# A change to a kernel

A Trainium2 kernel in raw Bass. Each change is traced through the code before it is run; then its result is given, and at the end why.

## The inputs

From the reference program:

~~~python
D_MODEL = 1024
BATCH = 1
SEQ = 512
DEPTH = 2
CHUNK = 64
Q_BLOCK = 128
HEAD_DIM = 64
N_HEADS_DIFF = 4
DIFF_V_DIM = 2 * HEAD_DIM
N_HEADS_SB = 8
N_HEADS_FOX = 8
W_DIFF = N_HEADS_DIFF * DIFF_V_DIM
W_SB = N_HEADS_SB * HEAD_DIM
W_FOX = N_HEADS_FOX * HEAD_DIM
D_MIX = W_DIFF + W_SB + W_FOX
ROT_DIM = HEAD_DIM // 4
ROPE_THETA = 500000.0
NORM_EPS = 1e-6
IN_SPLITS = [W_DIFF, W_DIFF, W_DIFF, W_DIFF,
             W_SB, W_SB, W_SB, W_SB,
             W_FOX, W_FOX, W_FOX, W_FOX,
             N_HEADS_FOX]
D_IN = sum(IN_SPLITS)
DEPTH_2 = 1
D_RNN = 1024
N_LRU_BLOCKS = 16
LRU_BLOCK = D_RNN // N_LRU_BLOCKS
CONV_WIDTH = 4
LRU_C = 8.0
ATTN_GROUPS = ((128, 1), (512, 4), (2048, 16))
N_GROUPS = len(ATTN_GROUPS)
HEADS_PER_GROUP = 4
HEAD_DIM_2 = 128
ATTN_WIDTH = N_GROUPS * HEADS_PER_GROUP * HEAD_DIM_2
ATTN_OUT_WIDTH = HEADS_PER_GROUP * HEAD_DIM_2
ROPE_DIM = HEAD_DIM_2 // 4
N_BRANCHES = 2
D_FF = ((8 * D_MODEL // 3 + 255) // 256) * 256
EPS = 1e-6
def setup_inputs(seed=0):
    out = dict(first_inputs(seed))
    for name, value in second_inputs(seed + 1).items():
        if name != "x":
            out[name + "_2"] = value
    return out
def setup_inputs(seed=0):
    import zlib
    import numpy as np
    out = dict(_drawn_inputs(seed))
    spreads = {}
    factors = {'diff_subln': 2.907,
     'pre_mix_norm_2': 3.445,
     'b_rg_2': 38.574,
     'b_ig_2': 27.355,
     'post_mix_norm_2': 5.13,
     'pre_ffn_norm_2': 12.353,
     'post_ffn_norm_2': 55.121,
     'conv_b_2': 4.478}
    for name, (base, spread) in spreads.items():
        noise = np.random.default_rng([zlib.crc32(name.encode()), seed]).standard_normal(out[name].shape)
        drawn = base * np.exp(spread * noise) if base else spread * noise
        out[name] = __import__('jax').numpy.asarray(drawn.astype(out[name].dtype))
    for name, factor in factors.items():
        out[name] = (out[name] * factor).astype(out[name].dtype)
    return out
~~~

## The kernel

This version passes the check below. Parts that the changes do not touch are left out, as marked.

~~~python
import math
import numpy as np
import concourse.bass as bass
from concourse import mybir
S, D, P = 512, 1024, 128
TT, DC = S // P, D // P
DEPTH, HD = 2, 64
KINDS = ("diff", "sb", "fox")
ROT1, ROT2 = 16, 32
H2, G2 = 4, 3
D_FF = 2816
FC = D_FF // P
NEG = -1e30
EPS = 1e-6
BC = 2
COLS = 512
RING = 4
LAM_INIT = [0.8 - 0.6 * math.exp(-0.3 * l) for l in range(DEPTH)]
HEADS_AT = {"diff": (10, 13, 16, 18), "sb": (11, 13, 16, 18), "fox": (12, 14, 16, 18), "dil": (8, 13, 17, 18)}
ATT_STEPS = 19
NORM_CHUNKS = (range(DC // 2), range(DC // 2, DC))
S0, S1, BT, BO = 4, 5, 6, 7
MASKS = ("causal", "strict", "chunk", "prev", "mod4d", "mod4", "mod16d", "mod16")
def plan():
    groups, steps, blocks = [], [], []
    def dense(tag, rows, orient, **more):
        g = dict(tag=tag, n=rows // BC, orient=orient, index=len(groups), first=len(blocks), **more)
        groups.append(g)
        out = []
        for k in range(g["n"]):
            out.append(("block", len(blocks), len(groups) - 1, k, (0, 1, 2, 3)))
            blocks.append((len(groups) - 1, k))
        out.append(("drain", len(groups) - 1))
        return out
    def weave(segments, others):
# ... lines 36 to 48 left out
    def tile_by_tile(dense_steps):
        *rest, one, two, drain = dense_steps
        return rest + [blk[:4] + ((j,),) for j in range(4) for blk in (one, two)] + [drain]
    def attention(l, kind):
        return [("att", l, kind, n, part) for n in range(ATT_STEPS) for part in range(2)]
    def project(tag, l, ki, m=0):
        turn = KINDS[ki] == "diff" and tag == "qk"
        out = dense(tag, DC, "tok" if turn or tag == "v" else "feat", l=l, kind=KINDS[ki], ki=ki, m=m)
        return out + ([("rope", len(groups) - 1)] if turn else [])
    def output(l, ki):
        return [st for m in range(2) for st in dense("o", 4, "tok", l=l, kind=KINDS[ki], ki=ki, m=m)]
    for l in range(DEPTH):
# ... lines 61 to 66 left out
        for ki, kind in enumerate(KINDS):
            more = ki + 1 < len(KINDS)
            done = 2 * HEADS_AT[kind][0]
            if ki == 0:
                parts = [(project("g", l, 0) + project("v", l, 1), done)]
            else:
                parts = [(output(l, ki - 1) + project("qk", l, ki, 1), 15), (project("g", l, ki), done)]
            ahead = project("qk", l, ki + 1, 0) if more else []
            parts.append((ahead + (project("v", l, 2) if ki == 1 else []), 2 * ATT_STEPS))
            steps += weave(parts, attention(l, kind))
        steps.append(("xback", l))
        steps += tile_by_tile(output(l, len(KINDS) - 1))
        steps.append(("post", l))
    steps.append(("norm", 2))
# ... lines 81 to 86 left out
    first_mix = dense("mix", DC, "feat", m=0, which=0)
    steps += weave(parts + [(first_mix[:2], len(lru))], lru) + first_mix[2:]
    steps += dense("mix", DC, "feat", m=1, which=0)
    steps.append(("angles",))
    for g in range(G2):
        for tag in ("q2", "k2"):
            steps += dense(tag, DC, "tok", g=g)
            steps += [("rope", len(groups) - 1)]
        steps += dense("v2", DC, "tok", g=g)
    steps += attention(2, "dil")
# ... lines 97 to 121 left out
    maps = 0
    def take(key, bank, signal=True):
        use[key] = (bank, used[bank], full[bank] + 1 if signal else None)
        used[bank] += 1
        full[bank] += 1 if signal else 0
    marks, count = {}, {}
    def mark(name, key):
        count[name] = count.get(name, 0) + 1
        marks[name, key] = count[name]
# ... lines 131 to 187 left out
def unit_maps(kind):
    return range(3 if kind == "dil" else 2)
def value_maps(kind):
    return {"diff": range(1), "dil": range(3)}.get(kind, range(2))
STEPS, GROUPS, BLOCKS, USE, MARKS = plan()
NB = len(BLOCKS)
def build(nc, x, wstream, w_ff, f_bias, lam_vec, subln, gains, post_gains, masks, ident_in, sel_in, rope1, positions,
          inv_freq, conv_w, conv_b, w_gates, b_gates, lru_lambda, x_spill, out):
    f32, f32r, bf16, i32 = mybir.dt.float32, mybir.dt.float32r, mybir.dt.bfloat16, mybir.dt.int32
    ALU, ACT, AX = mybir.AluOpType, mybir.ActivationFunctionType, mybir.AxisListType
    cursor = [(nc.sbuf_base + 63) // 64 * 64]
    def at(name, shape, dt, offset=None):
        size = int(np.prod(shape[1:])) * mybir.dt.size(dt)
        if offset is None:
            offset = cursor[0]
            cursor[0] += (size + 63) // 64 * 64
        return nc.alloc_sbuf_tensor_at(name, list(shape), dt, offset=offset)
# ... lines 205 to 207 left out
    act_at = cursor[0]
    act_hl = at("act_hl", [P, DC, 2, S], f32r)
    y_ffn = at("y_ffn", [P, TT, D], f32, act_at)
    ring_at = cursor[0]
# ... lines 212 to 240 left out
    PAD = 4
# ... lines 242 to 248 left out
    cursor[0] = max(cursor[0], arena + FC * 2 * S * 4)
    mask_b = at("mask_b", [P, len(MASKS) + 1, P], bf16)
    ident = at("ident", [P, P], f32)
    sel = at("sel", [P, 8], f32)
# ... lines 253 to 278 left out
    bank = [nc.alloc_psum_tensor(f"bank{i}", [P, S], f32) for i in range(8)]
    s_high_done = nc.alloc_semaphore("high_done")
    s_low_done = nc.alloc_semaphore("low_done")
    s_block_used = nc.alloc_semaphore("block_used")
    s_consts = nc.alloc_semaphore("consts")
    s_first = nc.alloc_semaphore("first")
    s_dve_step = nc.alloc_semaphore("dve_step")
    s_act_step = nc.alloc_semaphore("act_step")
    s_rows_max = nc.alloc_semaphore("rows_max")
    s_sticks = nc.alloc_semaphore("sticks")
    s_qk_high = nc.alloc_semaphore("qk_high")
    s_v_high = nc.alloc_semaphore("v_high")
    s_p_high = nc.alloc_semaphore("p_high")
    s_soft = nc.alloc_semaphore("soft")
    s_pv_done = nc.alloc_semaphore("pv_done")
    s_rms = nc.alloc_semaphore("rms")
    s_y_high = nc.alloc_semaphore("y_high")
    s_y_low = nc.alloc_semaphore("y_low")
    x_in = [nc.alloc_semaphore(f"x_in{t}") for t in range(TT)]
    s_x_new = nc.alloc_semaphore("x_new")
    s_h_scale = nc.alloc_semaphore("h_scale")
    s_h_rows = nc.alloc_semaphore("h_rows")
    s_norm_high = nc.alloc_semaphore("norm_high")
    s_gain_in = nc.alloc_semaphore("gain_in")
    s_roped = nc.alloc_semaphore("roped")
    s_ff_split = nc.alloc_semaphore("ff_split")
    s_ff_log = nc.alloc_semaphore("ff_log")
    s_ck_ready = nc.alloc_semaphore("ck_ready")
    s_lam_dots = nc.alloc_semaphore("lam_dots")
    s_lam_exp = nc.alloc_semaphore("lam_exp")
    s_spilled = nc.alloc_semaphore("spilled")
    s_wg_in = nc.alloc_semaphore("wg_in")
    s_conv_done = nc.alloc_semaphore("conv_done")
    s_ix_done = nc.alloc_semaphore("ix_done")
    s_exp_done = nc.alloc_semaphore("exp_done")
    s_am_done = nc.alloc_semaphore("am_done")
    s_mult_done = nc.alloc_semaphore("mult_done")
    s_lru_val = nc.alloc_semaphore("lru_val")
    s_lru_high = nc.alloc_semaphore("lru_high")
    s_lru_low = nc.alloc_semaphore("lru_low")
    s_lam_log = nc.alloc_semaphore("lam_log")
    s_lam8_ready = nc.alloc_semaphore("lam8_ready")
    s_ang_ready = nc.alloc_semaphore("ang_ready")
    s_sin_done = nc.alloc_semaphore("sin_done")
    s_mix_high = nc.alloc_semaphore("mix_high")
    s_mix_low = nc.alloc_semaphore("mix_low")
    s_hid_val = nc.alloc_semaphore("hid_val")
    s_hid_high = nc.alloc_semaphore("hid_high")
    s_hid_low = nc.alloc_semaphore("hid_low")
    s_x_back = nc.alloc_semaphore("x_back")
    s_stored = nc.alloc_semaphore("stored")
    s_y_scale = nc.alloc_semaphore("y_scale")
    s_setup = nc.alloc_semaphore("setup")
    loaded = [nc.alloc_semaphore(f"loaded{i}") for i in range(RING)]
    bank_full = [nc.alloc_semaphore(f"bank_full{i}") for i in range(8)]
    bank_free = [nc.alloc_semaphore(f"bank_free{i}") for i in range(8)]
    def full(key):
        return bank_full[USE[key][0]], USE[key][2]
    def drained(key):
        return bank_free[USE[key][0]], USE[key][1] + 1
    def earlier(key):
        return bank_free[USE[key][0]], USE[key][1]
    def tile_full(g, j):
        if j < 3:
            return full(("dense", g, j))
        return s_block_used, GROUPS[g]["first"] + GROUPS[g]["n"]
    def bank_of(key):
        return bank[USE[key][0]]
    def freed(key):
        return bank_free[USE[key][0]]
    def filled(key):
        return bank_full[USE[key][0]]
    def group(tag, **m):
        return next(g for g in GROUPS if g["tag"] == tag and all(g.get(k) == v for k, v in m.items()))
    def group_drained(g):
        return [drained(("dense", g["index"], j)) for j in range(4)]
    def group_turned(g):
        return [drained(("rope", g["index"], j)) for j in range(4)]
    def geometry(kind, a, i):
        first = max(i - 1, 0) if kind == "dil" and a == 0 else 0
        return first, i + 1 - first
    def mask_of(kind, a, i, kb):
        if kind == "dil":
            if a == 0:
                return "causal" if kb == i else "prev"
            return ("mod4", "mod16")[a - 1] + ("d" if kb == i else "")
        return {"diff": "chunk", "sb": "strict", "fox": "causal"}[kind] if kb == i else None
    def row_tile(kind, n):
        return n % 4 if kind == "dil" else 3 - n % 4
    def p_slot(kind, n, a):
        return (n % 2) * (3 if kind == "dil" else 2) + a
    def operand(g):
        if g["tag"] == "o" or (g["tag"] == "mix" and g["which"] == 1):
            return y_hl
        if g["tag"] == "mix":
            return lru_hl
        return hid_hl if g["tag"] == "down" else act_hl
    LAST = [group("o", l=l, ki=len(KINDS) - 1, m=1)["index"] for l in range(DEPTH)]
    LAST += [group("o2", m=1)["index"], group("down", m=1)["index"]]
    AFTER_NORM = {("qk", 0, 0, 0): 0, ("qk", 1, 0, 0): 1, ("xr", 0, 0, 0): 2, ("ffn", 0, 0, 0): 3}
    def values_before(gi):
        n = 0
        for st in STEPS:
            if st == ("drain", gi):
                return n
            if st[0] == "att" and 0 <= st[3] - 2 < 16 and st[4] == 0:
                n += len(value_maps(st[2]))
    def prev_kind(l, kind):
        order = [(i, k) for i in range(DEPTH) for k in KINDS]
        return order[order.index((l, kind)) - 1]
    def norm_blocks(i):
        n = 0
        for st in STEPS:
            if st[:2] == ("norm", i):
                return n
            n += st[0] == "block" and st[4][-1] == 3
    def o_end(l, kind):
        order = [(i, k) for i in range(DEPTH) for k in KINDS] + [(2, "dil")]
        pl, pk = order[order.index((l, kind)) - 1]
        g = group("o", l=pl, kind=pk, m=1)
        return g["first"] + g["n"]
    def ready(pe, l, kind, m=0):
        if kind == "dil":
            for g in range(G2):
                for done_tile in group_turned(group("q2", g=g)):
                    pe.wait_ge(*done_tile)
                for done_tile in group_turned(group("k2", g=g)):
                    pe.wait_ge(*done_tile)
            return
        for done_tile in (group_turned if kind == "diff" else group_drained)(group("qk", l=l, kind=kind, m=m)):
            pe.wait_ge(*done_tile)
        if kind == "fox":
            pe.wait_ge(s_ck_ready, l + 1)
    def values_ready(pe, l, kind):
        for v in ([group("v2", g=g) for g in range(G2)] if kind == "dil" else [group("v", l=l, kind=kind)]):
            for done_tile in group_drained(v):
                pe.wait_ge(*done_tile)
    FIRST = [(ident, ident_in), (g_pre, gains)]
    CONSTS = [(mask_b, masks), (sel, sel_in), (wff, w_ff),
              (fb, f_bias), (lv, lam_vec), (sub_g, subln), (rope_1, rope1), (posi, positions),
              (invf, inv_freq), (cw, conv_w), (cb, conv_b), (bg, b_gates), (lam8[:, 0], lru_lambda)]
    def whole(t):
        return t if isinstance(t, bass.AP) else t[tuple(slice(None) for _ in t.shape)]
    with nc.Block() as block:
# ... lines 423 to 447 left out
        def _(pool):
            def low(b, slot):
                pool.wait_ge(s_high_done, b + 1)
                nc.gpsimd.tensor_tensor(
                    w_hl[:, slot, 1].rearrange("p c n -> p (c n)"), w_raw[:, slot, :],
                    w_hl[:, slot, 0].rearrange("p c n -> p (c n)").bitcast(f32),
                    ALU.subtract).then_inc(s_low_done, 1)
            with pool.Fori(0, NB // RING) as turn:
                for slot in range(RING):
                    low(turn * RING + slot, slot)
            for b in range(NB // RING * RING, NB):
                low(b, b % RING)
        @block.tensor
        def _(pe):
            def three(out_ap, hi, lo, feat, start, stop):
                (wh, wl), (ah, al) = hi, lo
                if feat:
                    pe.matmul(out_ap, wh, ah, start=start, stop=False)
                    pe.matmul(out_ap, wh, al, start=False, stop=False)
                    return pe.matmul(out_ap, wl, ah, start=False, stop=stop)
                pe.matmul(out_ap, ah, wh, start=start, stop=False)
                pe.matmul(out_ap, ah, wl, start=False, stop=False)
                return pe.matmul(out_ap, al, wh, start=False, stop=stop)
            def product(b, gi, k, tiles):
                g = GROUPS[gi]
                A, w = operand(g), w_hl[:, b % RING]
                if tiles[0] == 0:
                    last = (k + 1) * BC
                    if g["tag"] == "o":
                        pe.wait_ge(s_y_low, MARKS["y_low", (g["l"], g["kind"], last - 1)])
                    if g["tag"] == "mix":
                        if g["which"] == 0:
                            pe.wait_ge(s_lru_low, last)
                        else:
                            pe.wait_ge(*drained(("Y", 2, "dil", last - 1)))
                    if g["tag"] == "o2":
                        pe.wait_ge(s_mix_low, last)
                    if g["tag"] == "down":
                        pe.wait_ge(s_hid_low, last)
                if tiles[0] == 0 and (g["tag"], g.get("l", 0), g.get("ki", 0), g.get("m", 0)) in AFTER_NORM:
                    for c in range(k * BC, (k + 1) * BC):
                        pe.wait_ge(*drained(("norm", AFTER_NORM[g["tag"], g.get("l", 0), g.get("ki", 0), g.get("m", 0)], c)))
                if tiles[0] == 0:
                    pe.wait_ge(s_low_done, b + 1)
                for j in tiles:
                    if k == 0:
                        if earlier(("dense", gi, j))[1] > 0:
                            pe.wait_ge(*earlier(("dense", gi, j)))
                    js = slice(j * P, (j + 1) * P)
                    for cc in range(BC):
                        c, feat = k * BC + cc, g["orient"] == "feat"
                        ws, as_ = (js, slice(None)) if feat else (slice(None), js)
                        mm = three(bank[j][:, :], (w[:, 0, cc, ws], w[:, 1, cc, ws]),
                                   (A[:, c, 0, as_], A[:, c, 1, as_]), feat,
                                   start=(c == 0), stop=(c == g["n"] * BC - 1))
                    if k == g["n"] - 1 and j < 3:
                        mm.then_inc(filled(("dense", gi, j)), 1)
                if tiles[-1] == 3:
                    mm.then_inc(s_block_used, 1)
            def norm_turn(i, part):
                for c in NORM_CHUNKS[part]:
                    if earlier(("norm", i, c))[1] > 0:
                        pe.wait_ge(*earlier(("norm", i, c)))
                for t in range(TT):
                    if part == 0:
                        pe.wait_ge(s_h_rows, i * TT + t + 1)
                    for c in NORM_CHUNKS[part]:
                        tr = pe.matmul(bank_of(("norm", i, c))[:, t * P:(t + 1) * P], x_res[:, t, c * P:(c + 1) * P],
                                       diag[:, t, :], start=True, stop=True)
                        if t == TT - 1:
                            tr.then_inc(filled(("norm", i, c)), 1)
            def forget(l):
                if earlier(("ff", l))[1] > 0:
                    pe.wait_ge(*earlier(("ff", l)))
                to = bank_of(("ff", l))
                pe.wait_ge(s_ff_split, l + 1)
                for c in range(DC):
                    mm = three(to[0:8, :], (wff_hl[:, 0, c], wff_hl[:, 1, c]), (act_hl[:, c, 0, :], act_hl[:, c, 1, :]),
                               True, start=(c == 0), stop=(c == DC - 1))
                mm.then_inc(filled(("ff", l)), 1)
            def rope_turn(gi, nth):
                pe.wait_ge(s_roped, nth)
                if nth == 1:
                    pe.wait_ge(s_first, 16 * len(FIRST))
                for j in range(4):
                    if earlier(("rope", gi, j))[1] > 0:
                        pe.wait_ge(*earlier(("rope", gi, j)))
                    to = bank_of(("rope", gi, j))
                    for t in range(TT):
                        tr = pe.transpose(to[:, t * P:(t + 1) * P], tok_tmp[:, t, j * P:(j + 1) * P], ident[:, :])
                    tr.then_inc(filled(("rope", gi, j)), 1)
            def scores(l, kind, n):
                p, i = n // 4, row_tile(kind, n)
                for a in unit_maps(kind):
                    first, nb = geometry(kind, a, i)
                    if earlier(("S", l, kind, n, a))[1] > 0:
                        pe.wait_ge(*earlier(("S", l, kind, n, a)))
                    to = bank_of(("S", l, kind, n, a))
                    rows, keys = slice(i * P, (i + 1) * P), slice(first * P, (first + nb) * P)
                    if kind == "dil":
                        pe.matmul(to[:, 0:nb * P], q2[:, a * H2 + p, rows], k2[:, a * H2 + p, keys], start=True, stop=False)
                    else:
                        pe.matmul(to[:, 0:nb * P], q_dup[:, p, a, rows], k_hl[:, p, a, keys], start=True, stop=False)
                        pe.matmul(to[:, 0:nb * P], q_low[:, p, a, rows], k_hl[:, p, a, keys], start=False, stop=False)
                    if kind == "fox":
                        pe.matmul(to[:, 0:nb * P], sel_r[:, 2 * p + a:2 * p + a + 1].broadcast_to([P, P]), ck[:, 0:nb * P],
                                  start=False, stop=False)
                    masked = [kb for kb in range(first, first + nb) if mask_of(kind, a, i, kb)]
                    for kb in masked:
                        cols = slice((kb - first) * P, (kb - first + 1) * P)
                        mm = pe.matmul(to[:, cols], mask_b[:, len(MASKS), :],
                                       mask_b[:, MASKS.index(mask_of(kind, a, i, kb)), :],
                                       start=False, stop=(kb == masked[-1]))
                    mm.then_inc(filled(("S", l, kind, n, a)), 1)
            def turn(l, kind, n, a):
                _, nb = geometry(kind, a, row_tile(kind, n))
                if earlier(("T", l, kind, n, a))[1] > 0:
                    pe.wait_ge(*earlier(("T", l, kind, n, a)))
                to = bank_of(("T", l, kind, n, a))
                pe.wait_ge(*drained(("S", l, kind, n, 1 if kind == "diff" else a)))
                for kb in range(nb):
                    tr = pe.transpose(to[:, kb * P:(kb + 1) * P],
                                      probs[:, p_slot(kind, n, a), kb * P:(kb + 1) * P], ident[:, :])
                tr.then_inc(filled(("T", l, kind, n, a)), 1)
            def values(l, kind, n):
# ... lines 573 to 576 left out
                for a in value_maps(kind):
                    first, nb = geometry(kind, a, i)
                    pe.wait_ge(*drained(("T", l, kind, n, a)))
                    slot = USE["map", l, kind, n, a] % 3
                    for kb in range(nb):
# ... lines 582 to 594 left out
            def heads_turn(l, kind, p):
                if earlier(("Y", l, kind, p))[1] > 0:
                    pe.wait_ge(*earlier(("Y", l, kind, p)))
                to = bank_of(("Y", l, kind, p))
                pe.wait_ge(*drained(("O", l, kind, 4 * p + 3)))
                for i in range(TT):
                    tr = pe.transpose(to[:, i * P:(i + 1) * P], y_tok[:, p, i, :], ident[:, :])
                tr.then_inc(filled(("Y", l, kind, p)), 1)
            def gates(c):
                if c == 0:
                    pe.wait_ge(s_wg_in, 16)
                pe.wait_ge(s_conv_done, c + 1)
                for w, name in enumerate("ri"):
                    if earlier((name, c))[1] > 0:
                        pe.wait_ge(*earlier((name, c)))
                    to = bank_of((name, c))
                    pe.matmul(to[:, :], wg[:, w * DC + c, :], xc[:, c, :], start=True, stop=True)\
                        .then_inc(filled((name, c)), 1)
            ropes = 0
            for st in STEPS:
# ... lines 615 to 620 left out
                elif st[0] == "ropeturn":
                    ropes += 1
                    rope_turn(st[1], ropes)
                    if ropes == 1:
                        pe.wait_ge(s_consts, 16 * len(CONSTS))
                elif st[:2] == ("lru", "decide"):
                    gates(st[2])
# ... lines 628 to 649 left out
        def _(act):
            step = [0]
            def link(ins):
                step[0] += 1
                ins.then_inc(s_act_step, 1)
                act.wait_ge(s_act_step, step[0])
            def high(b):
                if b >= NB:
                    return
                act.wait_ge(loaded[b % RING], 16 * (b // RING + 1))
                nc.scalar.activation(w_hl[:, b % RING, 0].rearrange("p c n -> p (c n)"), w_raw[:, b % RING, :],
                                     ACT.Copy).then_inc(s_high_done, 1)
            def row_scale(src, t, at_, first=None):
                lo = 0 if first is None else D // 2
                link(nc.scalar.activation(probs[:, 0:2, :].rearrange("p a s -> p (a s)")[:, lo:D], src[:, t, lo:D],
                                          ACT.Square, accum_out=stat[:, at_ + t:at_ + t + 1]))
                link(nc.scalar.activation(stat[:, at_ + 4 + t:at_ + 5 + t], stat[:, at_ + t:at_ + t + 1], ACT.Ln,
                                          bias=eps[:, 0:1] if first is None else first, scale=1.0 / D))
                return nc.scalar.activation(stat[:, at_ + 8 + t:at_ + 9 + t], stat[:, at_ + 4 + t:at_ + 5 + t],
                                            ACT.Exp, scale=-0.5)
            def norm_row(i, t):
                if i == 0:
                    act.wait_ge(x_in[t], 16)
                else:
                    act.wait_ge(s_x_new, (i - 1) * TT + t + 1)
                row_scale(x_res, t, 0).then_inc(s_h_scale, 1)
            def norm(i):
                if i == 0:
                    act.preload_act_table_set("natural_log_exp_and_others")
                    act.wait_ge(s_setup, 1)
                    for t in range(TT):
                        norm_row(0, t)
                    act.wait_ge(s_first, 16 * len(FIRST))
                act.dma_start(g_post[:, :], post_gains[i:i + 1, :].partition_broadcast(P)).then_inc(s_gain_in, 16)
                if i > 0:
                    act.wait_ge(s_block_used, norm_blocks(i))
            def norm_high(i, part):
                for c in NORM_CHUNKS[part]:
                    act.wait_ge(*full(("norm", i, c)))
                    nc.scalar.activation(act_hl[:, c, 0, :], bank_of(("norm", i, c))[:, :], ACT.Copy,
                                         scale=g_pre[:, i, c:c + 1]).then_inc(s_norm_high, 1)
            def forget(l):
                act.wait_ge(*drained(("ff", l)))
                link(nc.scalar.activation(ff_log, ff_in, ACT.Abs))
                link(nc.scalar.activation(ff_log, ff_log, ACT.Exp, scale=-1.0))
                nc.scalar.activation(ff_log, ff_log, ACT.Ln, bias=ones[0:8, 0:1]).then_inc(s_ff_log, 1)
                act.wait_ge(s_lam_dots, l + 1)
                nc.scalar.activation(lam[:, 2:4], lam[:, 0:2], ACT.Exp).then_inc(s_lam_exp, 1)
            def drain(gi):
# ... lines 699 to 712 left out
                for j in range(4):
                    act.wait_ge(*tile_full(gi, j))
                    ps = bank[j]
                    done = freed(("dense", gi, j))
                    if tag in ("qk", "q2", "k2") and g["orient"] == "tok":
                        nc.scalar.activation(tok_tmp[:, j, :], ps[:, :], ACT.Copy).then_inc(done, 1)
                    elif tag == "qk":
                        qk_high(g, j, ps)
# ... lines 721 to 723 left out
                    elif tag == "v":
                        nc.scalar.activation(vv[:, j, :], ps[:, :], ACT.Copy).then_inc(done, 1)
                    elif tag == "v2":
                        nc.scalar.activation(v2[:, j, g["g"] * COLS:(g["g"] + 1) * COLS], ps[:, :], ACT.Copy).then_inc(done, 1)
                    elif tag == "g":
                        nc.scalar.activation(gate[:, j, :], ps[:, :], ACT.Silu).then_inc(done, 1)
                    elif tag == "xr":
                        nc.scalar.activation(xpad[:, 4 * g["m"] + j, PAD:], ps[:, :], ACT.Copy).then_inc(done, 1)
                    elif tag == "gr":
                        nc.scalar.activation(gelu[:, 4 * g["m"] + j, :], ps[:, :], ACT.Gelu_apprx_tanh).then_inc(done, 1)
                    elif tag == "gate" and g["which"] == 0:
                        if j == 0:
                            act.wait_ge(s_spilled, 32)
                        nc.scalar.activation(mix[:, 4 * g["m"] + j, :], ps[:, :], ACT.Sigmoid).then_inc(done, 1)
                    elif tag == "gate":
                        if j == 0:
                            act.wait_ge(s_pv_done, values_before(gi))
                        nc.scalar.activation(sig[:, 4 * g["m"] + j, :], ps[:, :], ACT.Sigmoid).then_inc(done, 1)
                    elif tag == "ffn" and j < 2:
                        n = 2 * g["m"] + j
                        if n - 1 > 0:
                            act.wait_ge(s_hid_val, n - 1)
                        nc.scalar.activation(probs[:, j, :], ps[:, :], ACT.Silu).then_inc(done, 1)
                    elif tag == "ffn":
                        n = 2 * g["m"] + j - 2
# ... lines 749 to 752 left out
            def qk_high(g, j, ps):
                p, heads_ = 2 * g["m"] + j // 2, (slice(0, HD), slice(HD, P))
                if j % 2 == 0:
                    if (g["l"], g["ki"]) != (0, 0):
                        act.wait_ge(*full(("S",) + prev_kind(g["l"], g["kind"]) + (4 * p + 3, 1)))
                    for a in range(2):
                        for rows in heads_:
                            ins = nc.scalar.activation(q_dup[rows, p, a, :], ps[heads_[a], :], ACT.Copy, scale=HD ** -0.5)
                else:
                    for a in range(2):
                        ins = nc.scalar.activation(k_hl[heads_[a], p, a, :], ps[heads_[a], :], ACT.Copy)
                ins.then_inc(s_qk_high, 1)
            def rope(gi):
                g = GROUPS[gi]
                for j in range(4):
                    act.wait_ge(*full(("rope", gi, j)))
                    ps = bank_of(("rope", gi, j))
                    if g["tag"] == "qk":
                        qk_high(g, j, ps)
                        continue
                    scale = {"q2": (2 * HD) ** -0.5}.get(g["tag"], 1.0)
                    dst = {"q2": q2, "k2": k2}[g["tag"]]
                    nc.scalar.activation(dst[:, g["g"] * H2 + j, :], ps[:, :], ACT.Copy, scale=scale)\
                        .then_inc(freed(("rope", gi, j)), 1)
# ... lines 777 to 796 left out
            def turned(l, kind, n, a):
                _, nb = geometry(kind, a, row_tile(kind, n))
                m = USE["map", l, kind, n, a]
                act.wait_ge(*full(("T", l, kind, n, a)))
                if m > 2:
                    act.wait_ge(s_pv_done, m - 2)
                ps = bank_of(("T", l, kind, n, a))[:, 0:nb * P]
                if kind in ("sb", "fox"):
                    nc.scalar.activation(pt_hl[:, m % 3, 0, 0:nb * P], ps, ACT.Copy).then_inc(s_p_high, 1)
                    return
                nc.scalar.activation(probs_t[:, m % 3, 0:nb * P], ps, ACT.Copy).then_inc(freed(("T", l, kind, n, a)), 1)
            def row_rms(l, n):
                act.wait_ge(s_pv_done, USE["map", l, "diff", n, 0] + 1)
                link(nc.scalar.activation(y_sq[:, :], bank[BO][:, 0:P], ACT.Square, accum_out=stat[:, 16:17]))
                link(nc.scalar.activation(stat[:, 17:18], stat[:, 16:17], ACT.Ln, bias=eps[:, 0:1], scale=1.0 / P))
                nc.scalar.activation(stat[:, 18 + n % 2:19 + n % 2], stat[:, 17:18], ACT.Exp, scale=-0.5)\
                    .then_inc(s_rms, 1)
            def heads(l, kind, p):
                if kind == "dil":
                    act.wait_ge(*full(("Y", l, kind, p)))
                    ps = bank_of(("Y", l, kind, p))
                    src = ps[:, :]
                else:
                    act.wait_ge(*drained(("Y", l, kind, p)))
                    src = y_tmp[:, :]
                if p == 0 and (l, kind) != (0, KINDS[0]):
                    act.wait_ge(s_block_used, o_end(l, kind))
                nc.scalar.activation(y_hl[:, p, 0, :], src, ACT.Copy).then_inc(s_y_high, 1)
            def lru(part, c):
# ... lines 826 to 838 left out
                elif part == "decay":
                    act.wait_ge(*drained(("r", c)))
                    if c == 0:
                        act.wait_ge(s_lam8_ready, 1)
# ... lines 843 to 852 left out
            def first_half(i):
                y = y_ffn if i == 3 else y_acc
                if i == 2:
                    act.wait_ge(s_mix_low, DC)
                    act.dma_start(x_res[:, :, :], x_spill).then_inc(s_x_back, 16)
                for t in range(TT):
                    act.wait_ge(*drained(("dense", LAST[i] - 1, t)))
                    link(nc.scalar.activation(probs[:, 0, :], y[:, t, 0:D // 2], ACT.Square,
                                              accum_out=stat[:, 40 + t:41 + t]))
                link(nc.scalar.activation(stat[:, 44:48], stat[:, 40:44], ACT.Identity, bias=eps[:, 0:1], scale=1.0 / D))
            def post(i):
                y = y_ffn if i == 3 else y_acc
                if i >= 2:
                    act.preload_act_table_set("natural_log_exp_and_others")
                for t in range(TT):
                    act.wait_ge(*drained(("dense", LAST[i], t)))
                    row_scale(y, t, 20, stat[:, 44 + t:45 + t]).then_inc(s_y_scale, 1)
                    if i < 3 and t > 0:
                        norm_row(i + 1, t - 1)
                if i < 3:
                    norm_row(i + 1, TT - 1)
            for st in STEPS:
# ... lines 875 to 877 left out
                elif st[0] == "drain":
                    drain(st[1])
                    if st[1] + 1 in LAST:
                        first_half(LAST.index(st[1] + 1))
                elif st[0] == "norm":
                    norm(st[1])
# ... lines 884 to 925 left out
                elif st[0] == "mixsplit":
                    for c in range(4 * st[1], 4 * st[1] + 4):
                        act.wait_ge(*drained(("dense", group("mix", m=st[1], which=1)["index"], c % 4)))
                        nc.scalar.activation(act_hl[:, c, 0, :], mix[:, c, :], ACT.Copy).then_inc(s_mix_high, 1)
                elif st[0] == "post":
                    post(st[1])
        @block.vector
        def _(dve):
            step = [0]
            def link(ins):
                step[0] += 1
                ins.then_inc(s_dve_step, 1)
                dve.wait_ge(s_dve_step, step[0])
            def setup():
                link(nc.vector.memset(ones[:, :], 1.0))
                link(nc.vector.memset(zero[:, :], 0.0))
                link(nc.vector.memset(ck[:, :].bitcast(f32), 0.0))
                link(nc.vector.memset(eps[:, :], EPS))
                nc.vector.memset(sums[:, :, :], 0.0).then_inc(s_setup, 1)
                dve.wait_ge(s_setup, 1)
            def setup_constants():
                dve.wait_ge(s_consts, 16 * len(CONSTS))
                link(nc.vector.tensor_copy(sel_r[:, :], sel[:, :]))
                for l in range(DEPTH):
                    link(nc.vector.tensor_scalar(sub_g[:, l:l + 1], sub_g[:, l:l + 1], 1.0 - LAM_INIT[l], None, ALU.mult))
                for a, rows in enumerate((slice(HD, P), slice(0, HD))):
                    link(nc.vector.memset(q_low[rows, :, a, :].bitcast(f32), 0.0))
            def norm_row(i, t):
                dve.wait_ge(s_h_scale, i * TT + t + 1)
                nc.vector.tensor_scalar(diag[:, t, :], ident[:, :], stat[:, 8 + t:9 + t], None, ALU.mult)\
                    .then_inc(s_h_rows, 1)
            def norm(i):
                if i == 0:
                    dve.wait_ge(s_first, 16 * len(FIRST))
                    for t in range(TT):
                        norm_row(0, t)
            def norm_low(i, part):
                for c in NORM_CHUNKS[part]:
                    dve.wait_ge(s_norm_high, i * DC + c + 1)
                    nc.vector.scalar_tensor_tensor(
                        out=act_hl[:, c, 1, :], in0=bank[4 + c % 4][:, :], scalar=g_pre[:, i, c:c + 1],
                        in1=act_hl[:, c, 0, :].bitcast(f32), op0=ALU.mult, op1=ALU.subtract)\
                        .then_inc(freed(("norm", i, c)), 1)
            def forget_weights(l):
                link(nc.vector.tensor_copy(wff_hl[:, 0], wff[:, l]))
                nc.vector.tensor_tensor(wff_hl[:, 1], wff[:, l], wff_hl[:, 0].bitcast(f32), ALU.subtract)\
                    .then_inc(s_ff_split, 1)
                prod = y_tmp[:, 0:2 * HD].rearrange("p (a d) -> p a d", a=2)
                link(nc.vector.tensor_tensor(prod, lv[:, l, 0::2, :], lv[:, l, 1::2, :], ALU.mult))
                nc.vector.tensor_reduce(lam[:, 0:2], prod, AX.X, ALU.add).then_inc(s_lam_dots, 1)
            def forget(l):
                dve.wait_ge(*full(("ff", l)))
                ps = bank_of(("ff", l))
                nc.vector.tensor_scalar(ff_in, ps[0:8, :], fb[0:8, l:l + 1], None, ALU.add).then_inc(freed(("ff", l)), 1)
                dve.wait_ge(s_lam_exp, l + 1)
                link(nc.vector.tensor_tensor(lam[:, 5:6], lam[:, 3:4], lam[:, 2:3], ALU.subtract))
                link(nc.vector.tensor_scalar(lam[:, 4:5], lam[:, 5:6], -LAM_INIT[l], None, ALU.add))
                dve.wait_ge(s_ff_log, l + 1)
                dve.wait_ge(*drained(("ff", l)))
                link(nc.vector.scalar_tensor_tensor(out=ff_in, in0=ff_in, scalar=0.0, in1=ff_log,
                                                    op0=ALU.min, op1=ALU.subtract))
                link(nc.vector.tensor_tensor_scan(ckf[0:8, :], ones[0:8, 0:1].broadcast_to([8, S]), ff_in,
                                                  0.0, ALU.mult, ALU.subtract))
                link(nc.vector.tensor_copy(ck[0:8, :], ckf[0:8, :]))
                nc.vector.tensor_tensor(ck[32:40, :], ckf[0:8, :], ck[0:8, :].bitcast(f32), ALU.subtract)\
                    .then_inc(s_ck_ready, 1)
                dve.wait_ge(s_ck_ready, l + 1)
            def drain(gi, tiles=range(4)):
# ... lines 994 to 999 left out
                if tag == "v" and g["kind"] != "diff":
                    for j in range(4):
                        dve.wait_ge(s_v_high, MARKS["v_high", (gi, j)])
                        nc.vector.tensor_tensor(vhl[:, j, :, 0, :], bank[j][:, :].rearrange("p (h d) -> p h d", d=HD),
                                                vhl[:, j, :, 1, :].bitcast(f32), ALU.subtract)\
                            .then_inc(freed(("dense", gi, j)), 1)
# ... lines 1006 to 1008 left out
                for j in tiles:
# ... lines 1010 to 1014 left out
                    if tag == "o":
                        dst = y_acc[:, j, g["m"] * COLS:(g["m"] + 1) * COLS]
                        if g["ki"] == 0:
                            nc.vector.tensor_copy(dst, ps[:, :]).then_inc(done, 1)
                        else:
                            dve.wait_ge(*drained(("dense", group("o", l=g["l"], ki=g["ki"] - 1, m=g["m"])["index"], j)))
                            nc.vector.tensor_tensor(dst, ps[:, :], dst, ALU.add).then_inc(done, 1)
                    elif tag == "o2":
                        nc.vector.tensor_copy(y_acc[:, j, g["m"] * COLS:(g["m"] + 1) * COLS], ps[:, :]).then_inc(done, 1)
                    elif tag == "down":
                        nc.vector.tensor_copy(y_ffn[:, j, g["m"] * COLS:(g["m"] + 1) * COLS], ps[:, :]).then_inc(done, 1)
                    elif tag == "mix":
                        gates = group("gate", m=g["m"], which=g["which"])["index"]
                        dve.wait_ge(*drained(("dense", gates, j)))
                        dst = mix[:, 4 * g["m"] + j, :]
                        if g["which"] == 0:
                            nc.vector.tensor_tensor(dst, ps[:, :], dst, ALU.mult).then_inc(done, 1)
                        else:
                            link(nc.vector.tensor_tensor(y_tmp[:, :], ps[:, :], sig[:, 4 * g["m"] + j, :], ALU.mult))
                            nc.vector.tensor_tensor(dst, dst, y_tmp[:, :], ALU.add).then_inc(done, 1)
                            dve.wait_ge(*drained(("dense", gi, j)))
                    elif tag == "ffn":
                        n = 2 * g["m"] + j - 2
                        dve.wait_ge(*drained(("dense", gi, j - 2)))
                        if n - 1 > 0:
                            dve.wait_ge(s_hid_low, n - 1)
# ... lines 1041 to 1059 left out
            def rope_low(gi):
                if GROUPS[gi]["tag"] == "qk":
                    for j in range(4):
                        qk_low(GROUPS[gi], j, ("rope", gi, j))
            def rope(gi, nth):
                g = GROUPS[gi]
                for t in range(TT):
                    dve.wait_ge(*drained(("dense", gi, t)))
                if g["tag"] in ("q2", "k2"):
                    dve.wait_ge(s_sin_done, 1)
# ... lines 1070 to 1084 left out
            def stick(l, kind, n, a):
                _, nb = geometry(kind, a, row_tile(kind, n))
                row = probs[:, p_slot(kind, n, a), 0:nb * P - 1]
                ps = bank_of(("S", l, kind, n, a))
                back = ps[:, 0:nb * P][:, ::-1]
                dve.wait_ge(s_sticks, MARKS["sticks", (l, kind, n, a)])
                link(nc.vector.tensor_tensor_scan(back, back, zero[:, 0:1].broadcast_to([P, nb * P]), 1.0, ALU.mult, ALU.add))
                nc.vector.tensor_tensor(row, ps[:, 1:nb * P], row, ALU.mult).then_inc(freed(("S", l, kind, n, a)), 1)
# ... lines 1093 to 1106 left out
            def inverses(l, kind, n):
                par = n % 2
                if kind == "diff":
                    dve.wait_ge(*drained(("S", l, kind, n, 0)))
                    dve.wait_ge(s_soft, MARKS["soft", (l, kind, n, 1)])
                else:
                    for a in unit_maps(kind):
                        dve.wait_ge(*drained(("S", l, kind, n, a)))
                if kind == "dil":
                    link(nc.vector.tensor_reduce(stat[:, 36:37], sums[:, par, 0:3], AX.X, ALU.add))
# ... lines 1117 to 1126 left out
            def turned(l, kind, n, a):
# ... lines 1128 to 1131 left out
                if kind in ("sb", "fox"):
                    dve.wait_ge(s_p_high, MARKS["p_high", (l, kind, n, a)])
                    nc.vector.tensor_tensor(pt_hl[:, m % 3, 1, 0:nb * P], ps, pt_hl[:, m % 3, 0, 0:nb * P].bitcast(f32),
                                            ALU.subtract).then_inc(done, 1)
                    return
                dve.wait_ge(*full(("T", l, kind, n, a)))
                if m > 2:
                    dve.wait_ge(s_pv_done, m - 2)
                nc.vector.tensor_copy(probs_t[:, m % 3, 0:nb * P], ps).then_inc(done, 1)
            def outputs(l, kind, n):
                p, i = n // 4, row_tile(kind, n)
# ... lines 1143 to 1146 left out
                if kind == "diff":
                    dve.wait_ge(s_rms, MARKS["rms", (l, kind, n)])
                    nc.vector.tensor_scalar(dst, o[:, 0:P], stat[:, 18 + n % 2:19 + n % 2], None, ALU.mult).then_inc(done, 1)
                    return
                if kind == "dil":
                    nc.vector.tensor_scalar(dst, o[:, 0:P], rinv[:, n % 4, 0:1], None, ALU.mult).then_inc(done, 1)
                    return
                passes = o[:, 0:2 * P].rearrange("p (a h d) -> p a d h", a=2, h=2)
                heads_ = dst.rearrange("p (a d) -> p a d", a=2)
                if kind == "sb":
                    nc.vector.tensor_reduce(heads_, passes, AX.X, ALU.add).then_inc(done, 1)
                    return
                both = o[:, 2 * P:3 * P].rearrange("p (a d) -> p a d", a=2)
                link(nc.vector.tensor_reduce(both, passes, AX.X, ALU.add))
                nc.vector.tensor_tensor(heads_, both, rinv[:, n % 4, 0:2].unsqueeze(2).broadcast_to([P, 2, HD]), ALU.mult)\
                    .then_inc(done, 1)
            def heads(l, kind, p):
                dve.wait_ge(*full(("Y", l, kind, p)))
# ... lines 1165 to 1176 left out
                dve.wait_ge(s_y_high, MARKS["y_high", (l, kind, p)])
                dve.wait_ge(*drained(("Y", l, kind, p)))
                nc.vector.tensor_tensor(y_hl[:, p, 1, :], y_tmp[:, :], y_hl[:, p, 0, :].bitcast(f32), ALU.subtract)\
                    .then_inc(s_y_low, 1)
                dve.wait_ge(s_y_low, MARKS["y_low", (l, kind, p)])
            def convolve(c):
                if c % 4 == 0:
                    for done_tile in group_drained(group("xr", m=c // 4)):
                        dve.wait_ge(*done_tile)
                dst = xc[:, c, :]
                link(nc.vector.tensor_scalar(dst, xpad[:, c, 1:1 + S], cw[:, c, 0:1], cb[:, c:c + 1], ALU.mult, ALU.add))
                for j in range(1, 3):
                    link(nc.vector.scalar_tensor_tensor(out=dst, in0=xpad[:, c, 1 + j:1 + j + S], scalar=cw[:, c, j:j + 1],
                                                        in1=dst, op0=ALU.mult, op1=ALU.add))
                nc.vector.scalar_tensor_tensor(out=dst, in0=xpad[:, c, 4:4 + S], scalar=cw[:, c, 3:4], in1=dst,
                                               op0=ALU.mult, op1=ALU.add).then_inc(s_conv_done, 1)
            def lru_low(c):
                dve.wait_ge(s_lru_high, c + 1)
                nc.vector.tensor_tensor(lru_hl[:, c, 1, :], gelu[:, c, :], lru_hl[:, c, 0, :].bitcast(f32), ALU.subtract)\
                    .then_inc(s_lru_low, 1)
            def lru(part, c):
                if part == "decide":
# ... lines 1199 to 1207 left out
                    if c + 1 < DC and c + 1 != DC // 2:
                        convolve(c + 1)
                    dve.wait_ge(*drained(("i", c)))
                    nc.vector.tensor_tensor(xc[:, c, :], probs[:, 4 + c % 2, :], xc[:, c, :], ALU.mult).then_inc(s_ix_done, 1)
                elif part == "decay":
# ... lines 1213 to 1233 left out
            def angles():
# ... lines 1235 to 1251 left out
                PI = 3.1415925
# ... lines 1253 to 1323 left out
def kernel(**inputs):
# ... lines 1325 to 1329 left out
    def by_chunk(v):
        v = v.reshape(v.shape[:-1] + (-1, P))
        return np.ascontiguousarray(np.moveaxis(v, -1, 0))
# ... lines 1333 to 1407 left out
    for name, v in given.items():
        given[name] = v = np.ascontiguousarray(v)
        args[name] = nc.dram_tensor(name, v.shape, mybir.dt.from_np(v.dtype), kind="ExternalInput").ap()
    args["x_spill"] = nc.dram_tensor("x_spill", (P, TT, D), mybir.dt.float32, kind="Internal").ap()
    args["out"] = nc.dram_tensor("out", (1, S, D), mybir.dt.float32, kind="ExternalOutput").ap()
# ... lines 1413 to 1415 left out
~~~

## The check

Each version is built for the chip and then run in the instruction-level simulator with its race detector on. The run must end, and the outputs must be finite and agree with the reference within bounds. A version can fail by a data race, a semaphore race, a deadlock, NaN or inf, wrong values, a read of memory that it has not written, or a refusal by the build. The simulator fills memory that was never written with NaN and refuses most reads of bytes that still belong to an earlier tile. The race detector takes semaphore waits and drains, with what follows from them, as order. Queue order serves between TensorE's matmuls and transposes, except in the row-tile case below; on another engine it does not order a compute instruction's write after an earlier compute instruction's read, whatever the distance. It also counts as data races, when nothing orders them, two engines on one PSUM bank and 32-partition quadrant, reads included; two matmuls from different row tiles of one tiling mode into one bank and quadrant; and two Pool instructions in which different Q7 cores both read or both write the same 16 partitions, the cores being counted from each operand's start partition. A wait on an engine's compute instruction covers its earlier compute instructions. Most reads of SBUF or PSUM bytes last written under another tensor's name are refused, padding included.

## Change 1, to the kernel above

~~~diff
--- before.py
+++ after.py
@@ -504,11 +504,20 @@
                         mm.then_inc(filled(("dense", gi, j)), 1)
                 if tiles[-1] == 3:
                     mm.then_inc(s_block_used, 1)
+            def keep_busy(done, n):
+                pe.wait_ge(*drained(done))
+                for _ in range(n):
+                    pe.matmul(bank[0][:, :], mask_b[:, len(MASKS), :], mask_b[:, 0:4, :].rearrange("p a n -> p (a n)"),
+                              start=True, stop=True)
             def norm_turn(i, part):
+                if i > 0 and part == 0:
+                    keep_busy(("dense", LAST[i - 1], 0), 10)
                 for c in NORM_CHUNKS[part]:
                     if earlier(("norm", i, c))[1] > 0:
                         pe.wait_ge(*earlier(("norm", i, c)))
                 for t in range(TT):
+                    if part == 0 and i > 0 and t > 0:
+                        keep_busy(("dense", LAST[i - 1], 0), 5)
                     if part == 0:
                         pe.wait_ge(s_h_rows, i * TT + t + 1)
                     for c in NORM_CHUNKS[part]:
@@ -516,6 +525,8 @@
                                        diag[:, t, :], start=True, stop=True)
                         if t == TT - 1:
                             tr.then_inc(filled(("norm", i, c)), 1)
+                if i > 0 and part == 0:
+                    keep_busy(("dense", LAST[i - 1], 0), 4)
             def forget(l):
                 if earlier(("ff", l))[1] > 0:
                     pe.wait_ge(*earlier(("ff", l)))
~~~

### Trace

1. The diff, hunk by hunk.
 - New helper `keep_busy(done, n)`: a wait on `drained(done)`, then n matmuls into `bank[0][:, :]` reading `mask_b`; no increments.
 - `norm_turn`, part 0, i > 0: 10 such matmuls at entry.
 - In the t loop, part 0, t = 1, 2, 3: 5 more before the `s_h_rows` wait.
 - After the t loop, part 0: 4 more. All use the key `("dense", LAST[i - 1], 0)`.

2. Operand legality. `mask_b` is `[P, len(MASKS) + 1, P]` in bf16, so [128, 9, 128]. `mask_b[:, len(MASKS), :]` is row block 8, [128, 128], the stationary operand. `mask_b[:, 0:4, :]` is contiguous, and its rearrangement gives [128, 512]. The output is [128, 512] fp32, 2 KiB, exactly one bank, which the Trainium skill gives as the limit for one matmul. Both operands are bf16 in SBUF, all from partition 0, so no second row tile arises. Legal.

3. Is `mask_b` loaded by then? It is in `CONSTS`. The PE executes `pe.wait_ge(s_consts, 16 * len(CONSTS))` after its first rope turn, and the first diff `qk` projection of layer 0 creates that turn. The earliest junk matmul is at i = 1, after layer 0's last output projection, hence later on the PE queue. The masks are 13 loads, and the wait asks for all 208 increments. No unwritten read.

4. Indices and keys. i = 1, 2, 3 give `LAST[0]`, `LAST[1]`, `LAST[2]`: the `o` groups of layers 0 and 1 (ki = 2, m = 1) and `o2` (m = 1). Each key `("dense", g, 0)` has tile 0, which `bank_of` equivalents place in `bank[j]`, bank 0. `product` uses `earlier(("dense", gi, j))` on the same bookkeeping. i = 0 is excluded, so `LAST[-1]` is never taken.

5. Does a reader still use bank 0 when the junk lands? For `o` with ki = 2, the DVE executes `tensor_tensor(dst, ps[:, :], dst, ALU.add).then_inc(done, 1)`; for `o2` it is `tensor_copy(...).then_inc(done, 1)`. `drained` is that count, `USE[key][1] + 1`, so the matmul follows the completed read. ScalarE's `first_half` and `post` read `y_acc` or `y_ffn` in SBUF, not the bank. The collision rule is thus met for bank 0.

6. Could a later use of bank 0 already be live at norm turn part 0? At i = 1 the printed steps run `tile_by_tile(output(...))`, `post`, then the next layer; its first group, qk, is in `AFTER_NORM` and needs norm chunks 0 and 1 in block 0, and these come from part 0. The same holds for `xr` at norm 2 and `ffn` at norm 3. Part of `plan` is left out, but any of these groups placed before part 0 would wait on its own later norm. Part 1 gets no junk, so interleaved blocks there are not touched.

7. Do the norm banks clash? `norm_low` reads `bank[4 + c % 4]`; part 0 has c = 0..3, banks 4 to 7. The norm sums cannot be overwritten by bank 0 writes, and the zero region of `start=True` is bank 0 only.

8. What does the next bank 0 user see? Its first matmul has `start=(c == 0)` or `start=True`, so it clears the bits and overwrites. Matmuls complete in program order per the Trainium skill, so junk lands first. Its reader waits on `bank_full[0]` or an increment by that later matmul. Junk raises nothing, so thresholds do not shift. Junk values are products with finite masks and are not read.

9. Deadlock? The wait at i = 1 needs the DVE drain of `LAST[0]` tile 0. Its matmuls, including `then_inc(filled(...), 1)` at j = 0, precede norm_turn on the PE. The DVE drain needs nothing from the norm. The middle trip, t = 2, waits on the same count, already met; 5 matmuls run and then `s_h_rows` is awaited. The last keep_busy likewise passes. In total 10 + 15 + 4 = 29 matmuls per norm.

10. Semaphore race? The repeated wait uses the threshold the next dense use of bank 0 would wait for through `earlier`. Further increments of `bank_free[0]` need a later PE fill, issued after part 0. The count is unique.

11. No fault was found. The riskiest access is the bank 0 overwrite after the last output group, closed by `pe.wait_ge(*drained(done))`. The omitted step lines are the residual doubt. The forecast is a pass, with PE filler work that leaves results unchanged.

Verdict before the run: it passes the check (chance of passing: 94 in 100).

### Result

The version passed the check. It also gave the right result on a Trainium2 chip.

## Why change 1 passed

A near version failed with a data race:

~~~text
RaceCondition: Single-core race (core 0)
WRITE(act_hl_51) without proper synchronization with prior op READ(act_hl_51) which is PE instruction #2501, but this WRITE is only synchronized with PE instructions through #2494.
Prior Instruction I-3355 :  PE Matmult out=[dt.float32@bank0_set:[[512, 128], [1, 512]]] in=[dt.float32r@act_hl_51_set:[[8192, 128], [1, 512]], dt.float32r@act_hl_51_set:[[8192, 128], [1, 128]]] start_tensor_calc=True stop_tensor_calc=True tile_size=(128, 128) tile_position=(0, 0) 
[cut]
~~~

From that version to this one:

~~~diff
--- before.py
+++ after.py
@@ -508,5 +508,6 @@
                 pe.wait_ge(*drained(done))
                 for _ in range(n):
-                    pe.matmul(bank[0][:, :], act_hl[:, 0, 0, 0:P], act_hl[:, 0, 0, :], start=True, stop=True)
+                    pe.matmul(bank[0][:, :], mask_b[:, len(MASKS), :], mask_b[:, 0:4, :].rearrange("p a n -> p (a n)"),
+                              start=True, stop=True)
             def norm_turn(i, part):
                 if i > 0 and part == 0:
~~~

The easiest place to break is the operand read by the last four matmuls, `keep_busy(("dense", LAST[i - 1], 0), 4)`. They follow `tr.then_inc(filled(("norm", i, c)), 1)`, the signal on which ScalarE writes `act_hl[:, c, 0, :]` in `norm_high`. Nothing holds that write for the filler.

In the near version the filler read `act_hl[:, 0, 0, :]`. Its message has the write ordered only through PE #2494, with the read at #2501. Likely #2494 is the fill of chunk 0 in bank 4: chunks 1 to 3 then make three matmuls and the filler four, reaching 2501. The message does not print the writing instruction, so that pairing is an inference. The race rule comes from the check and the message: a wait covers PE work up to the incrementing matmul, not later matmuls.

The passing version reads `mask_b`. It has its own space in `at("mask_b", ...)`, and its only printed write is the load in `CONSTS`, which the PE awaits with `pe.wait_ge(s_consts, 16 * len(CONSTS))` after the first rope turn. No printed line overwrites it later.

The output is safe too: `pe.wait_ge(*drained(done))` puts the filler after the DVE's read of bank 0, and the next dense group starts with `start=(c == 0)`.

The trace in hindsight. The forecast was right. Steps 3 and 5 carry it: the masks are loaded before use, and bank 0 is drained. The trace missed the deciding question: it asked who writes `mask_b` before the read, not whether anyone overwrites the operand after it, which is what broke the near version. Step 11 accordingly put the risk on the bank 0 overwrite.

Step 3 is false in "The masks are 13 loads": `mask_b` is one of 13 loads in `CONSTS`; the wait value of 208 is right. The 29 filler matmuls in step 9 recount correctly.

Steps 6 and 10 rest on the partly omitted `plan` for no dense group using bank 0 before part 0; the passing run settles that in the simulator for this schedule.

To carry over. When filler matmuls are added after the matmul that signals a consumer, check that no engine rewrites their operands on that signal, as well as that their output bank is drained.
